# A change to a kernel

A Trainium2 kernel in raw Bass. Each change is traced through the code before it is run; then its result is given, and at the end why.

## The inputs

From the reference program:

~~~python
D_MODEL = 1024
BATCH = 1
SEQ = 256
DEPTH = 2
D_RNN = D_MODEL
RG_HEADS = 4
RG_BLOCK = D_RNN // RG_HEADS
RG_CONV_WIDTH = 4
RG_C = 8.0
D_CONV = D_MODEL
CONV_KERNEL = 31
D_FF = D_MODEL * 7 // 2
N_EXPERTS = 8
TOP_K = 2
D_FF_EXPERT = D_MODEL * 7 // 2
RMS_EPS = 1e-6
LN_EPS = 1e-5
kernel_name = "hybrid_rglru_conformer_moe_trunk"
_drawn_inputs = setup_inputs
def setup_inputs(seed: int = 0) -> dict:
    key = jax.random.key(seed)
    ks = jax.random.split(key, 32)
    f32 = jnp.float32
    n_even = (DEPTH + 1) // 2
    n_odd = DEPTH // 2
    def nrm(k, shape, fan_in):
        return jax.random.normal(k, shape, f32) * (fan_in ** -0.5)
    def small(k, shape, scale=0.02):
        return jax.random.normal(k, shape, f32) * scale
    u = jax.random.uniform(ks[11], (n_even, D_RNN), f32, minval=0.9, maxval=0.999)
    rec_lambda = jnp.log(u) - jnp.log1p(-u)
    return {
        "x": jax.random.normal(ks[0], (BATCH, SEQ, D_MODEL), f32),
        "norm_mix": 1.0 + small(ks[1], (DEPTH, D_MODEL)),
        "norm_ffn": 1.0 + small(ks[2], (DEPTH, D_MODEL)),
        "norm_out": 1.0 + small(ks[3], (D_MODEL,)),
        "rec_w_in": nrm(ks[4], (n_even, D_MODEL, 2 * D_RNN), D_MODEL),
        "rec_conv_w": nrm(ks[5], (n_even, RG_CONV_WIDTH, D_RNN), RG_CONV_WIDTH),
        "rec_conv_b": small(ks[6], (n_even, D_RNN)),
        "rec_gate_a_w": nrm(ks[7], (n_even, RG_HEADS, RG_BLOCK, RG_BLOCK), RG_BLOCK),
        "rec_gate_a_b": small(ks[8], (n_even, RG_HEADS, RG_BLOCK)),
        "rec_gate_x_w": nrm(ks[9], (n_even, RG_HEADS, RG_BLOCK, RG_BLOCK), RG_BLOCK),
        "rec_gate_x_b": small(ks[10], (n_even, RG_HEADS, RG_BLOCK)),
        "rec_lambda": rec_lambda,
        "rec_w_out": nrm(ks[12], (n_even, D_RNN, D_MODEL), D_RNN),
        "ffn_w_gate_up": nrm(ks[13], (n_even, D_MODEL, 2 * D_FF), D_MODEL),
        "ffn_w_down": nrm(ks[14], (n_even, D_FF, D_MODEL), D_FF),
        "cnv_w_pw1": nrm(ks[15], (n_odd, D_MODEL, 2 * D_CONV), D_MODEL),
        "cnv_b_pw1": small(ks[16], (n_odd, 2 * D_CONV)),
        "cnv_dw_w": nrm(ks[17], (n_odd, CONV_KERNEL, D_CONV), CONV_KERNEL),
        "cnv_dw_b": small(ks[18], (n_odd, D_CONV)),
        "cnv_ln_g": 1.0 + small(ks[19], (n_odd, D_CONV)),
        "cnv_ln_b": small(ks[20], (n_odd, D_CONV)),
        "cnv_w_pw2": nrm(ks[21], (n_odd, D_CONV, D_MODEL), D_CONV),
        "cnv_b_pw2": small(ks[22], (n_odd, D_MODEL)),
        "moe_router": nrm(ks[23], (n_odd, D_MODEL, N_EXPERTS), D_MODEL),
        "moe_w_gate_up": nrm(ks[24], (n_odd, N_EXPERTS, D_MODEL, 2 * D_FF_EXPERT), D_MODEL),
        "moe_w_down": nrm(ks[25], (n_odd, N_EXPERTS, D_FF_EXPERT, D_MODEL), D_FF_EXPERT),
    }
def setup_inputs(seed=0):
    import zlib
    import numpy as np
    out = dict(_drawn_inputs(seed))
    spreads = {}
    factors = {'norm_out': 27.07,
     'rec_gate_a_b': 8.0,
     'rec_gate_x_b': 8.0,
     'cnv_ln_b': 2.967,
     'cnv_b_pw1': 3.46,
     'cnv_dw_b': 2.718,
     'cnv_ln_g': 2.818}
    for name, (base, spread) in spreads.items():
        noise = np.random.default_rng([zlib.crc32(name.encode()), seed]).standard_normal(out[name].shape)
        drawn = base * np.exp(spread * noise) if base else spread * noise
        out[name] = __import__('jax').numpy.asarray(drawn.astype(out[name].dtype))
    for name, factor in factors.items():
        out[name] = (out[name] * factor).astype(out[name].dtype)
    return out
~~~

## The kernel

This version passes the check below. Parts that the changes do not touch are left out, as marked.

~~~python
import concourse.bass as bass
from concourse import mybir
from contextlib import ExitStack
F32 = mybir.dt.float32
F32R = mybir.dt.float32r
I32 = mybir.dt.int32
ACT = mybir.ActivationFunctionType
ALU = mybir.AluOpType
AX = mybir.AxisListType
P = 128
D = 1024
SEQ = 256
TT = SEQ // P
KT = D // P
FF = D * 7 // 2
NC = 512
NB = FF // NC
HEADS = 4
NE = 8
# ... lines 20 to 23 left out
RAW = 6
PARTS = 3
UNIT = 2048
BLOCK_UNITS = 6
EXPERT_UNITS = NB * BLOCK_UNITS
V_MIX, V_FFN, V_CW, V_CB, V_GA, V_GX, V_LAM = 0, 2, 4, 8, 9, 10, 11
# ... lines 30 to 35 left out
U_FFN = 14
U_PW1 = U_FFN + EXPERT_UNITS
# ... lines 38 to 45 stand in the diff
        def sem(name):
            return ctx.enter_context(nc.semaphore(name))
# ... lines 48 to 52 left out
        res = sb("res", [P, TT, D])
# ... lines 54 to 62 left out
        with ExitStack() as s:
# ... lines 64 to 66 left out
            rtmp = sb("rtmp", [P, KT, SEQ], F32, s)
# ... lines 68 to 72 left out
            rg = sb("rg", [P, KT, SEQ], F32, s)
            ig = sb("ig", [P, KT, SEQ], F32, s)
            root = sb("root", [P, KT, SEQ], F32, s)
            sp = sb("sp", [P, 8, KT], F32, s)
        with ExitStack() as s:
            normed_f = sb("normed_f", [P, TT, D], F32, s)
# ... lines 79 to 84 left out
            xs_hi = sb("xs_hi", [P, TT, D], F32R, s)
            xs_lo = sb("xs_lo", [P, TT, D], F32R, s)
            xe_hi = sb("xe_hi", [P, KT, P], F32R, s)
            xe_lo = sb("xe_lo", [P, KT, P], F32R, s)
            pick = sb("pick", [P, TT, P], F32R, s)
            place_e = sb("place_e", [P, TT, P], F32R, s)
            with ExitStack() as s2:
                routed_t = sb("routed_t", [P, 4, NC], F32, s2)
            ye_hi = sb("ye_hi", [P, D], F32R, s)
            ye_lo = sb("ye_lo", [P, D], F32R, s)
            zeros = sb("zeros", [P, NC], F32R, s)
            iota = sb("iota", [P, 2 * P], F32, s)
            earlier = sb("earlier", [P, NE, NE], F32, s)
            upper = sb("upper", [P, P], F32, s)
            ones = sb("ones", [P, P], F32, s)
# ... lines 100 to 103 left out
            chosen = sb("chosen", [P, TT, NE], F32, s)
            gate = sb("gate", [P, TT, NE], F32, s)
            slot = sb("slot", [P, TT, NE + 1], F32, s)
            small = sb("small", [P, 8], F32, s)
            most = sb("most", [P, 1], I32, s)
        with ExitStack() as s:
            normed_c = sb("normed_c", [P, TT, D], F32, s)
# ... lines 111 to 113 left out
            dw = sb("dw", [P, KT, SEQ], F32, s)
            sq = sb("sq", [P, KT, SEQ], F32, s)
# ... lines 116 to 124 left out
        ps = ctx.enter_context(nc.psum_tensor("ps", [P, 8, NC], F32))
        unit_landed = [sem(f"unit_landed{i}") for i in range(RAW)]
        hi_ready, lo_ready, units_used = sem("hi_ready"), sem("lo_ready"), sem("units_used")
# ... lines 128 to 134 left out
        dve_step = sem("dve_step")
# ... lines 136 to 139 left out
        y_out, r_out, i_out, gated = sem("y_out"), sem("r_out"), sem("i_out"), sem("gated")
        lam_exp, lam_ready, tau_ready, root_ready = sem("lam_exp"), sem("lam_ready"), sem("tau_ready"), sem("root_ready")
        decay_ready = sem("decay_ready")
        lam_neg = sem("lam_neg")
        z_ready, z_hi_r, z_lo_r = sem("z_ready"), sem("z_hi_r"), sem("z_lo_r")
        res_ready = sem("res_ready")
        f_sil, f_hid, f_t, f_hthi, f_htlo = (sem(n) for n in ("f_sil", "f_hid", "f_t", "f_hthi", "f_htlo"))
        c_sig, c_u = sem("c_sig"), sem("c_u")
        diag_ready, diag_used, dw_done = sem("diag_ready"), sem("diag_used"), sem("dw_done")
        mean_t, centred, sq_ready, var_t, lnv_ready, lnr_ready, ln_done, silu_c = (sem(n) for n in (
# ... lines 150 to 152 left out
        xs_ready, xs_hi_r, xs_lo_r, xr_t, xr_out = sem("xs_ready"), sem("xs_hi_r"), sem("xs_lo_r"), sem("xr_t"), sem("xr_out")
        router_landed, router_ready, logit_rows_r = sem("router_landed"), sem("router_ready"), sem("logit_rows_r")
        logits_t, ranked, counted, exp_l, pick_r, pick_t, place_r = (sem(n) for n in (
            "logits_t", "ranked", "counted", "exp_l", "pick_r", "pick_t", "place_r"))
        lmax_r, most_r = sem("lmax_r"), sem("most_r")
        gathered, xe_hi_r, xe_lo_r = sem("gathered"), sem("xe_hi_r"), sem("xe_lo_r")
        m_sil, m_hid, m_t, m_hthi, m_htlo = (sem(n) for n in (
            "m_sil", "m_hid", "m_t", "m_hthi", "m_htlo"))
        ye_hi_r, ye_lo_r, scattered, added = (sem(n) for n in (
# ... lines 162 to 168 left out
        def half(mat, kh, col):
            return tile4(mat[kh * NC:(kh + 1) * NC, col:col + NC])
        rec_units = ([half(A["rec_w_in"][0], kh, D + g * NC) for g in range(2) for kh in range(2)]
                     + [half(A["rec_w_in"][0], kh, 0) for kh in range(2)]
                     + [A[n][0].rearrange("h (k p) j -> p (h k) j", p=P) for n in ("rec_gate_a_w", "rec_gate_x_w")]
# ... lines 174 to 180 stand in the diff
        moe_gu = A["moe_w_gate_up"][0]
        moe_dn = A["moe_w_down"][0].rearrange("e f n -> (e f) n")
        @block.sync
        def _(sp_):
            sp_.dma_start(res[:, 0, :], A["x"][0][0:P, :]).then_inc(x_landed, 16)
            sp_.dma_start(res[:, 1, :], A["x"][0][P:SEQ, :]).then_inc(x_landed, 16)
            def load(base, src, rounds=0):
                slot_n = base % RAW
                if base >= RAW:
                    sp_.wait_ge(lo_ready, base - (RAW - 1) + RAW * rounds)
# ... lines 191 to 274 left out
        def _(act):
# ... lines 276 to 278 left out
            def link(ins):
                steps[0] += 1
                ins.then_inc(act_step, 1)
                act.wait_ge(act_step, steps[0])
            def split_hi(base, rounds=0):
                slot_n, part = base % RAW, base % PARTS
                act.wait_ge(unit_landed[slot_n], 16 * (base // RAW + 1) + 16 * rounds)
                if base >= PARTS:
                    act.wait_ge(units_used, base - (PARTS - 1) + RAW * rounds)
                nc.scalar.activation(w_hi[:, part, :], raw[:, slot_n, :], ACT.Copy).then_inc(hi_ready, 1)
# ... lines 289 to 293 left out
            def norm_square(n, keep):
                for c in range(2):
                    if n:
                        act.wait_ge(res_ready, 2 * (n - 1) + c + 1)
# ... lines 298 to 300 left out
            def norm_hi(n, vrow):
                act.wait_ge(colv_ready, 1)
                for k in range(KT):
                    act.wait_ge(norm_t, 4 * n + k // 2 + 1)
# ... lines 305 to 313 stand in the diff
            def x_evac(g):
                act.wait_ge(units_used, 2 * g + 2)
                b = 4 - 4 * g
                nc.scalar.activation(xpad[:, 4 * g:4 * g + 4, REC_TAPS - 1:], ps[:, b:b + 4, 0:SEQ], ACT.Copy).then_inc(x_out, 1)
            def xc_round(g):
                act.wait_ge(conv_done, g + 1)
                nc.scalar.activation(xc_hi[:, 4 * g:4 * g + 4, :], xc[:, 4 * g:4 * g + 4, :], ACT.Copy).then_inc(xc_hi_r, 1)
            def y_evac(g, used):
                act.wait_ge(units_used, used)
# ... lines 323 to 334 left out
            split_hi(7)
            y_evac(0, 6)
            split_hi(8)
# ... lines 338 to 358 stand in the diff
            split_hi(12)
            act.wait_ge(z_ready, 2)
# ... lines 361 to 369 stand in the diff
                    nc.scalar.activation(sil[:, t, :], ps[:, 2 * t, :], ACT.Silu, scale=rstd[:, t:t + 1]).then_inc(f_sil, 1)
            def round_hidden(j):
                for t in range(TT):
                    act.wait_ge(f_t, TT * j + t + 1)
                    nc.scalar.activation(ht_hi[:, t, :, :], ps[:, 2 * t + 1, :].rearrange("p (q n) -> p q n", q=4),
                                         ACT.Copy).then_inc(f_hthi, 1)
# ... lines 376 to 388 left out
            split_hi(U_PW1), split_hi(U_PW1 + 1)
            norm_square(2, normed_c)
            split_hi(U_PW1 + 2)
# ... lines 392 to 407 stand in the diff
                    n = k * PE_TAPS + i
                    if n >= 4:
# ... lines 410 to 421 stand in the diff
                    g = k // 4
                    s = slice(4 * g, 4 * g + 4)
                    act.wait_ge(silu_c, k + 1)
                    nc.scalar.activation(z_hi[:, s, :], act_c[:, s, :], ACT.Copy).then_inc(cz_hi, 1)
            split_hi(U_PW2 + 3)
            act.wait_ge(res_ready, 5)
            half_squares(0, normed_f)
            act.wait_ge(res_ready, 6)
            act.dma_start(grow[:, :], A["norm_ffn"][1:2, :].broadcast_to([P, D])).then_inc(late_landed, 16)
            half_squares(1, normed_f)
# ... lines 432 to 452 stand in the diff
                        act.wait_ge(m_hid, s0 + s)
                    nc.scalar.activation(sil[:, 0, :], ps[:, 0, :], ACT.Silu).then_inc(m_sil, 1)
                def round_hidden(s):
                    act.wait_ge(m_t, s0 + 1 + s)
                    nc.scalar.activation(ht_hi[:, 0, :, :].rearrange("p q n -> p (q n)"), ps[:, 2, :],
                                         ACT.Copy).then_inc(m_hthi, 1)
                def round_output(e, used):
                    act.wait_ge(units_used, used)
                    nc.scalar.activation(ye_hi[:, :], ps[:, 4:6, :].rearrange("p b n -> p (b n)"), ACT.Copy).then_inc(ye_hi_r, 1)
                def keep_place(e, scattered_before):
                    if scattered_before is not None:
                        act.wait_ge(scattered, scattered_before)
                    act.wait_ge(pick_t, e + 1 + p * (NE + 1))
                    nc.scalar.activation(place_e[:, :, :].rearrange("p t n -> p (t n)"), ps[:, 3, 0:TT * P],
                                         ACT.Copy).then_inc(place_r, 1)
# ... lines 468 to 486 left out
                keep_place(0, None)
                with act.Fori(2, NB) as j:
                    step(0, j)
                tokens_in(1)
# ... lines 491 to 504 stand in the diff
            with act.If(crowd > P):
                expert_pass(1, N_UNITS)
            act.wait_ge(moe_over, 1)
            act.dma_start(grow[:, :], A["norm_out"].rearrange("(o n) -> o n", o=1).broadcast_to([P, D])).then_inc(gout_landed, 16)
# ... lines 509 to 511 left out
        def _(dve):
            steps = [0]
            def link(ins):
                steps[0] += 1
                ins.then_inc(dve_step, 1)
                dve.wait_ge(dve_step, steps[0])
            def split_lo(base, rounds=0):
                slot_n, part = base % RAW, base % PARTS
                dve.wait_ge(hi_ready, base + 1 + RAW * rounds)
                nc.vector.tensor_tensor(w_lo[:, part, :], raw[:, slot_n, :], w_hi[:, part, :].bitcast(F32),
                                        ALU.subtract).then_inc(lo_ready, 1)
            def mean_square(n):
                dve.wait_ge(squares, 2 * TT * (n + 1))
                nc.vector.scalar_tensor_tensor(out=var[:], in0=ss[:, 0, :], scalar=RMS_EPS, in1=ss[:, 1, :],
                                               op0=ALU.add, op1=ALU.add).then_inc(var_ready, 1)
            def norm_scale(n, keep):
                mean_square(n)
                dve.wait_ge(rstd_ready, n + 1)
                for c in range(2):
                    s = slice(c * NC, (c + 1) * NC)
                    for t in range(TT):
                        ins = nc.vector.tensor_scalar(keep[:, t, s], res[:, t, s], rstd[:, t:t + 1], None, ALU.mult)
                    ins.then_inc(normed_ready, 1)
# ... lines 535 to 592 left out
            link(nc.vector.scalar_tensor_tensor(out=sp[:, 6, :], in0=acc, scalar=2.0, in1=sp[:, 5, :],
                                                op0=ALU.mult, op1=ALU.add))
            nc.vector.tensor_scalar(sp[:, 7, :], sp[:, 6, :], 4.0, None, ALU.mult)
            nc.vector.tensor_scalar(sp[:, 0, :], sp[:, 6, :], -8.0, None, ALU.mult).then_inc(lam_ready, 1)
            split_lo(9), split_lo(10)
# ... lines 598 to 616 stand in the diff
                    dve.wait_ge(units_used, used - 1 + c)
                    for t in range(TT):
                        s = slice(c * NC, (c + 1) * NC)
                        ins = nc.vector.tensor_tensor(res[:, t, s], res[:, t, s], ps[:, bank + 2 * t + c, :], ALU.add)
# ... lines 621 to 628 stand in the diff
            ins.then_inc(router_ready, 1)
            def hidden_block(j, up_done):
                dve.wait_ge(units_used, up_done)
                for t in range(TT):
                    dve.wait_ge(f_sil, TT * j + t + 1)
                    nc.vector.scalar_tensor_tensor(out=hid[:, t, :], in0=ps[:, 2 * t + 1, :], scalar=rstd[:, t:t + 1],
                                                   in1=sil[:, t, :], op0=ALU.mult, op1=ALU.mult).then_inc(f_hid, 1)
            def rest_hidden(j):
                for t in range(TT):
                    dve.wait_ge(f_hthi, TT * j + t + 1)
                    nc.vector.tensor_tensor(ht_lo[:, t, :, :].rearrange("p q n -> p (q n)"), ps[:, 2 * t + 1, :],
                                            ht_hi[:, t, :, :].bitcast(F32).rearrange("p q n -> p (q n)"),
                                            ALU.subtract).then_inc(f_htlo, 1)
            split_lo(U_FFN + 3)
            dve.wait_ge(rstd_ready, 2)
            with dve.Fori(1, NB) as j:
# ... lines 645 to 649 left out
                for k in range(3, 6):
                    split_lo(first + k, j)
            split_lo(U_PW1 - 2), split_lo(U_PW1 - 1)
            hidden_block(NB - 1, U_PW1 - 2)
# ... lines 654 to 666 stand in the diff
                    nc.vector.scalar_tensor_tensor(
                        out=upad[:, k, DW_TAPS - 1:], in0=ps[:, 4 + i, 0:SEQ],
                        scalar=colv[:, k, V_PW:V_PW + 1], in1=sig[:, i, :], op0=ALU.add, op1=ALU.mult).then_inc(c_u, 1)
# ... lines 670 to 680 left out
            def join_taps(g):
                for k in range(4 * g, 4 * g + 4):
                    dve.wait_ge(diag_used, (k + 1) * PE_TAPS)
                    nc.vector.tensor_tensor(dw[:, k, :], dw[:, k, :], ps[:, k % 4, 0:SEQ], ALU.add).then_inc(dw_done, 1)
# ... lines 685 to 702 left out
            for g in range(2):
                s = slice(4 * g, 4 * g + 4)
                nc.vector.tensor_tensor(dw[:, s, :], dw[:, s, :], ps[:, 4:5, 0:SEQ].broadcast_to([P, 4, SEQ]),
                                        ALU.subtract).then_inc(centred, 1)
            for g in range(2):
                dve.wait_ge(sq_ready, g + 1)
                nc.vector.tensor_reduce(sq_sum[:, g, :], sq[:, 4 * g:4 * g + 4, :].rearrange("p k n -> p n k"),
                                        AX.X, ALU.add).then_inc(sq_sum_ready, 1)
            dve.wait_ge(var_t, 1)
            nc.vector.tensor_scalar(ln_var[:], ps[:, 5, 0:TT], LN_EPS, None, ALU.add).then_inc(lnv_ready, 1)
            dve.wait_ge(lnr_ready, 1)
            for t in range(TT):
# ... lines 715 to 723 stand in the diff
                dve.wait_ge(cz_hi, g + 1)
                nc.vector.tensor_tensor(z_lo[:, s, :], act_c[:, s, :], z_hi[:, s, :].bitcast(F32), ALU.subtract).then_inc(cz_lo, 1)
            split_lo(U_PW2 + 3)
# ... lines 727 to 731 left out
            mean_square(3)
            dve.wait_ge(rstd_ready, 4)
            dve.wait_ge(late_landed, 32)
# ... lines 735 to 743 stand in the diff
                ins = nc.vector.tensor_scalar(logit[:, t, :], ps[:, 1, t * NE:(t + 1) * NE], rstd[:, t:t + 1], None, ALU.mult)
            link(ins)
            for t in range(TT):
                other = logit[:, t:t + 1, :].broadcast_to([P, NE, NE])
# ... lines 748 to 754 left out
            link(nc.vector.tensor_tensor(cmp_gt[:, :, :, :].rearrange("p t a b -> p (t a b)"),
                                         cmp_gt[:, :, :, :].rearrange("p t a b -> p (t a b)"),
                                         cmp_eq[:, :, :, :].rearrange("p t a b -> p (t a b)"), ALU.add))
            link(nc.vector.tensor_reduce(rank[:, :, :].rearrange("p t e -> p (t e)"),
                                         cmp_gt[:, :, :, :].rearrange("p t a b -> p (t a) b"), AX.X, ALU.add))
            nc.vector.tensor_scalar(chosen[:, :, :], rank[:, :, :], 1.5, None, ALU.is_lt).then_inc(ranked, 1)
# ... lines 761 to 782 stand in the diff
                    for t in range(TT):
                        ins = nc.vector.tensor_scalar(pick[:, t, :], iota[:, p * P:(p + 1) * P],
# ... lines 785 to 795 stand in the diff
                    nc.vector.tensor_tensor(hid[:, 0, :], sil[:, 0, :], ps[:, 1, :], ALU.mult).then_inc(m_hid, 1)
                def rest_hidden(s):
                    dve.wait_ge(m_hthi, s0 + 1 + s)
                    nc.vector.tensor_tensor(ht_lo[:, 0, :, :].rearrange("p q n -> p (q n)"), ps[:, 2, :],
# ... lines 800 to 812 stand in the diff
                    for k in (0, 1):
                        split_lo(first - 2 + k, s)
                    if output_of_last:
                        rest_output(e - 1)
# ... lines 817 to 821 left out
                    for k in (4, 5):
                        split_lo(first - 2 + k, s)
                    hidden(s, first + 2 + RAW * s)
# ... lines 825 to 830 stand in the diff
                split_lo(first + 3)
                hidden(0, first + 4)
# ... lines 833 to 839 left out
                with dve.Fori(1, NE) as e:
                    step(e, 0)
                    step(e, 1, output_of_last=True)
                    make_pick(e + 1)
                    with dve.Fori(2, NB) as j:
# ... lines 845 to 855 stand in the diff
            with dve.If(crowd > P):
                expert_pass(1, N_UNITS)
            nc.vector.memset(small[:, 7:8], 0.0).then_inc(moe_over, 1)
# ... lines 859 to 861 left out
            for t in range(TT):
                nc.vector.scalar_tensor_tensor(out=normed_f[:, t, :], in0=res[:, t, :], scalar=rstd[:, t:t + 1],
                                               in1=grow[:, :], op0=ALU.mult, op1=ALU.mult).then_inc(out_ready, 1)
        @block.tensor
        def _(pe):
# ... lines 867 to 880 left out
            def channel_major(u0, banks, xt, fresh=None):
                for kh in range(2):
                    if fresh is not None:
                        pe.wait_ge(xt_lo_ready, fresh + 4 * (kh + 1))
                    u = u0 + kh
                    pe.wait_ge(lo_ready, u + 1)
                    q = u % PARTS
                    for nt in range(4):
                        for k in range(4):
                            c = slice(k * NC + nt * P, k * NC + nt * P + P)
                            ins = passes(ps[:, banks + nt, 0:SEQ], (w_hi[:, q, c], w_lo[:, q, c]),
                                         (xt[0][:, 4 * kh + k, :], xt[1][:, 4 * kh + k, :]),
                                         start=(kh == 0 and k == 0), stop=(kh == 1 and k == 3))
                    ins.then_inc(units_used, 1)
# ... lines 895 to 914 left out
            xt = (xt_hi, xt_lo)
# ... lines 916 to 966 left out
            def ffn_down(j, base, rounds=0, first=False):
                for c in range(2):
# ... lines 969 to 975 left out
                    ins.then_inc(units_used, 1)
# ... lines 977 to 987 left out
            ffn_down(NB - 1, U_PW1 - 2)
# ... lines 989 to 999 stand in the diff
                pe.wait_ge(c_u, k + 1)
                if k >= 4:
                    pe.wait_ge(dw_done, k - 3)
                for i in range(PE_TAPS):
                    n = k * PE_TAPS + i
                    pe.wait_ge(diag_ready, n + 1)
                    nc.tensor.matmul(ps[:, k % 4, 0:SEQ], diag[:, n % 4, :], upad[:, k, i:i + SEQ],
                                     start=(i == 0), stop=(i == PE_TAPS - 1)).then_inc(diag_used, 1)
# ... lines 1008 to 1032 left out
            ins.then_inc(logits_t, 1)
            pe.wait_ge(ranked, 1)
            nc.tensor.matmul(ps[:, 6, 0:NE], upper[:], chosen[:, 0, :], start=True, stop=True)
            nc.tensor.matmul(ps[:, 6, NE:2 * NE], ones[:], chosen[:, 0, :], start=True, stop=False)
            nc.tensor.matmul(ps[:, 6, NE:2 * NE], upper[:], chosen[:, 1, :], start=False, stop=True)
            nc.tensor.matmul(ps[:, 7, 0:NE], ones[:], chosen[:, 0, :], start=True, stop=False)
# ... lines 1039 to 1049 stand in the diff
                            ins = project(ps[:, bank, :], (xe_hi[:, kk, :], xe_lo[:, kk, :]), q, k,
                                          start=(kk == 0), stop=(kk == KT - 1), loose=False)
                        ins.then_inc(units_used, 1)
# ... lines 1053 to 1055 left out
                def down(s, base, rounds=0):
                    pe.wait_ge(m_htlo, s0 + 1 + s)
                    for c in range(2):
# ... lines 1059 to 1062 left out
                        ins.then_inc(units_used, 1)
                def gather(n):
                    pe.wait_ge(pick_r, n + 1 + p * (NE + 1))
                    for k in range(KT):
                        dst = ps[:, 6 + k // 4, (k % 4) * P:(k % 4 + 1) * P]
                        for t in range(TT):
# ... lines 1069 to 1084 stand in the diff
                                         skip_group_check=True)
                def step(e, j, scatter_last=False):
                    s = NB * e + j
                    pe.wait_ge(m_sil, s0 + s)
# ... lines 1089 to 1107 stand in the diff
                pe.wait_ge(place_r, n0 + 1)
                gather(1)
# ... lines 1110 to 1131 stand in the diff
            pe.wait_ge(most_r, 1)
            crowd = pe.value_load(most[0:1, 0:1], min_val=0, max_val=SEQ)
# ... lines 1134 to 1157 left out
~~~

## The check

Each version is built for the chip and then run in the instruction-level simulator with its race detector on. The run must end, and the outputs must be finite and agree with the reference within bounds. A version can fail by a data race, a semaphore race, a deadlock, NaN or inf, wrong values, a read of memory that it has not written, or a refusal by the build. The simulator fills memory that was never written with NaN and refuses most reads of bytes that still belong to an earlier tile. The race detector takes semaphore waits and drains, with what follows from them, as order. Queue order serves between TensorE's matmuls and transposes, except in the row-tile case below; on another engine it does not order a compute instruction's write after an earlier compute instruction's read, whatever the distance. It also counts as data races, when nothing orders them, two engines on one PSUM bank and 32-partition quadrant, reads included; two matmuls from different row tiles of one tiling mode into one bank and quadrant; and two Pool instructions in which different Q7 cores both read or both write the same 16 partitions, the cores being counted from each operand's start partition. A wait on an engine's compute instruction covers its earlier compute instructions. Most reads of SBUF or PSUM bytes last written under another tensor's name are refused, padding included.

## Change 1, to the kernel above

~~~diff
--- before.py
+++ after.py
@@ -38,8 +38,9 @@
 U_PW2 = U_PW1 + 8
 U_MOE = U_PW2 + 4
 N_UNITS = U_MOE + NE * EXPERT_UNITS
-TURN_BANKS = ((0, 1, 2, 3), (0, 2, 1, 3), (0, 1, 2, 3))
-PE_TAPS = 13
+TURN_BANKS = ((0, 1, 2, 3), (0, 2, 1, 3), (4, 6, 5, 7))
+LAST_BANKS = (6, 0)
+PE_TAPS = 14
 def build(nc, A, out):
     ctx = ExitStack()
     with ctx:
@@ -174,7 +175,7 @@
                      + [half(A["rec_w_in"][0], kh, NC) for kh in range(2)]
                      + [half(A["rec_w_out"][0], kh, g * NC) for kh in range(2) for g in range(2)])
         conv_units = ([half(A["cnv_w_pw1"][0], kh, side * D + g * NC)
-                       for g in range(2) for side in range(2) for kh in range(2)]
+                       for g in range(2) for side in (1, 0) for kh in range(2)]
                       + [half(A["cnv_w_pw2"][0], kh, g * NC) for kh in range(2) for g in range(2)])
         ffn_gu = A["ffn_w_gate_up"][0]
         ffn_dn = A["ffn_w_down"][0]
@@ -305,9 +306,9 @@
                     nc.scalar.activation(xt_hi[:, k, :], ps[:, TURN_BANKS[n][k // 2], (k % 2) * SEQ:(k % 2 + 1) * SEQ], ACT.Copy,
                                          scale=colv[:, k, vrow:vrow + 1]).then_inc(xt_hi_ready, 1)
             norm_square(0, normed)
-            split_hi(0), split_hi(1)
+            split_hi(0)
             norm_hi(0, V_MIX)
-            split_hi(2)
+            split_hi(1), split_hi(2)
             act.wait_ge(lam_neg, 1)
             nc.scalar.activation(sp[:, 1, :], sp[:, 0, :], ACT.Exp).then_inc(lam_exp, 1)
             split_hi(3)
@@ -338,21 +339,23 @@
             act.wait_ge(units_used, U_GATES + 1)
             gate_evac(0, rg, 0, V_GA, r_out)
             gate_evac(1, rg, 0, V_GA, r_out)
-            act.wait_ge(lam_ready, 1)
-            act.wait_ge(r_out, KT)
-            for k in range(KT):
-                nc.scalar.activation(rtmp[:, k, :], rg[:, k, :], ACT.Exp, scale=sp[:, 0, k:k + 1]).then_inc(decay_ready, 1)
             split_hi(9)
             act.wait_ge(units_used, U_GATES + 2)
             gate_evac(0, ig, 4, V_GX, i_out)
             gate_evac(1, ig, 4, V_GX, i_out)
-            for k in range(KT):
-                nc.scalar.activation(rg[:, k, :], rg[:, k, :], ACT.Tanh, scale=sp[:, 7, k:k + 1]).then_inc(tau_ready, 1)
+            split_hi(10)
+            act.wait_ge(lam_ready, 1)
+            act.wait_ge(r_out, KT)
             for g in range(2):
                 s = slice(4 * g, 4 * g + 4)
+                for k in range(4 * g, 4 * g + 4):
+                    nc.scalar.activation(rtmp[:, k, :], rg[:, k, :], ACT.Exp, scale=sp[:, 0, k:k + 1]).then_inc(decay_ready, 1)
+                for k in range(4 * g, 4 * g + 4):
+                    nc.scalar.activation(rg[:, k, :], rg[:, k, :], ACT.Tanh, scale=sp[:, 7, k:k + 1]).then_inc(tau_ready, 1)
                 act.wait_ge(tau_ready, 4 * g + 4)
                 nc.scalar.activation(root[:, s, :], rg[:, s, :], ACT.Sqrt).then_inc(root_ready, 1)
-                split_hi(10 + g)
+                if g == 0:
+                    split_hi(11)
             act.wait_ge(z_ready, 1)
             nc.scalar.activation(xc_hi[:, 0:4, :], yb[:, 0:4, :], ACT.Copy).then_inc(z_hi_r, 1)
             y_evac(1, U_Y1 + 2)
@@ -361,9 +364,9 @@
             nc.scalar.activation(xc_hi[:, 4:8, :], yb[:, 4:8, :], ACT.Copy).then_inc(z_hi_r, 1)
             split_hi(13)
             split_hi(14), split_hi(15)
+            norm_hi(1, V_FFN)
             norm_square(1, normed_f)
             split_hi(16)
-            norm_hi(1, V_FFN)
             def silu_gates(j, gate_done):
                 act.wait_ge(units_used, gate_done)
                 for t in range(TT):
@@ -392,16 +395,14 @@
             act.dma_start(bias_row[:, :], A["cnv_b_pw2"][0:1, :].broadcast_to([P, D])).then_inc(late_landed, 16)
             norm_hi(2, V_MIX + 1)
             split_hi(U_PW1 + 3)
-            for i in (4, 5):
-                split_hi(U_PW1 + i)
             for g in range(2):
-                act.wait_ge(units_used, U_PW1 + 4 * g + 4)
+                act.wait_ge(units_used, U_PW1 + 4 * g + 2)
                 for i in range(4):
                     if g:
                         act.wait_ge(c_u, i + 1)
                     nc.scalar.activation(sig[:, i, :], ps[:, i, 0:SEQ], ACT.Sigmoid,
                                          bias=colv[:, 4 * g + i, V_PW + 1:V_PW + 2]).then_inc(c_sig, 1)
-                for u in ((U_PW1 + 6, U_PW1 + 7, U_PW2, U_PW2 + 1) if g == 0 else (U_PW2 + 2,)):
+                for u in range(U_PW1 + 4 + 4 * g, U_PW1 + 8 + 4 * g - g):
                     split_hi(u)
             for k in range(KT):
                 for i in range(PE_TAPS):
@@ -410,12 +411,12 @@
                         act.wait_ge(diag_used, n - 3)
                     nc.scalar.activation(diag[:, n % 4, :], ident[:], ACT.Copy,
                                          scale=colv[:, k, V_DW + i:V_DW + i + 1]).then_inc(diag_ready, 1)
-            act.wait_ge(centred, 2)
             for g in range(2):
                 s = slice(4 * g, 4 * g + 4)
+                act.wait_ge(centred, g + 1)
                 nc.scalar.activation(sq[:, s, :], dw[:, s, :], ACT.Square).then_inc(sq_ready, 1)
             for k in range(KT):
-                act.wait_ge(ln_done, k // 4 + 1)
+                act.wait_ge(ln_done, k // 2 + 1)
                 nc.scalar.activation(act_c[:, k, :], sq[:, k, :], ACT.Silu, scale=colv[:, k, V_LNG:V_LNG + 1],
                                      bias=colv[:, k, V_LNB:V_LNB + 1]).then_inc(silu_c, 1)
                 if k % 4 == 3:
@@ -432,21 +433,24 @@
             for b in range(4):
                 act.wait_ge(xr_t, b + 1)
                 nc.scalar.activation(routed_t[:, b, :], ps[:, 4 + b, :], ACT.Copy).then_inc(xr_out, 1)
-            for t in range(TT):
-                act.wait_ge(xs_ready, t + 1)
-                nc.scalar.activation(xs_hi[:, t, :], normed_f[:, t, :], ACT.Copy).then_inc(xs_hi_r, 1)
+            act.wait_ge(xs_ready, 1)
+            nc.scalar.activation(xs_hi[:, 0, :], normed_f[:, 0, :], ACT.Copy).then_inc(xs_hi_r, 1)
             act.wait_ge(logits_t, 1)
             nc.scalar.activation(logit_rows[:, :], ps[0:NE, 0, 0:SEQ], ACT.Copy).then_inc(logit_rows_r, 1)
+            act.wait_ge(xs_ready, 2)
+            nc.scalar.activation(xs_hi[:, 1, :], normed_f[:, 1, :], ACT.Copy).then_inc(xs_hi_r, 1)
             act.wait_ge(lmax_r, 1)
             nc.scalar.activation(gate[:, :, :], gate[:, :, :], ACT.Exp).then_inc(exp_l, 1)
             def expert_pass(p, first):
                 n0, s0 = p * NE, p * NE * NB
+                y0, a0 = p * (NE + 1), p * TT * (NE + 1)
                 def tokens_in(n):
-                    act.wait_ge(gathered, n + 1 + p * (NE + 1))
                     if not isinstance(n, int) or n > 0:
                         act.wait_ge(units_used, RAW * (NB * n - 1) + first + 2)
-                    nc.scalar.activation(xe_hi[:, :, :].rearrange("p k n -> p (k n)"),
-                                         ps[:, 6:8, :].rearrange("p b n -> p (b n)"), ACT.Copy).then_inc(xe_hi_r, 1)
+                    for h in range(2):
+                        act.wait_ge(gathered, 2 * n + h + 1 + 2 * p * (NE + 1))
+                        nc.scalar.activation(xe_hi[:, 4 * h:4 * h + 4, :].rearrange("p k n -> p (k n)"),
+                                             ps[:, 6 + h, :], ACT.Copy).then_inc(xe_hi_r, 1)
                 def silu(s, gate_done):
                     act.wait_ge(units_used, gate_done)
                     if not isinstance(s, int):
@@ -491,14 +495,17 @@
                 with act.Fori(1, NE) as e:
                     step(e, 0)
                     step(e, 1, output_of_last=True)
-                    keep_place(e, TT * (n0 + e))
+                    keep_place(e, a0 + TT * e)
                     with act.Fori(2, NB) as j:
                         step(e, j)
                     tokens_in(e + 1)
                 last = first + NE * EXPERT_UNITS - 2
-                split_hi(last), split_hi(last + 1)
+                split_hi(last)
                 round_hidden(NE * NB - 1)
-                round_output(NE - 1, last + 2)
+                split_hi(last + 1)
+                for c in range(2):
+                    act.wait_ge(units_used, last + 1 + c)
+                    nc.scalar.activation(ye_hi[:, c * NC:(c + 1) * NC], ps[:, 4 + c, :], ACT.Copy).then_inc(ye_hi_r, 1)
             expert_pass(0, U_MOE)
             act.wait_ge(most_r, 1)
             crowd = act.value_load(most[0:1, 0:1], min_val=0, max_val=SEQ)
@@ -598,19 +605,19 @@
             for g in range(2):
                 s = slice(4 * g, 4 * g + 4)
                 dve.wait_ge(decay_ready, 4 * g + 4)
+                dve.wait_ge(gated, g + 1)
+                link(nc.vector.scalar_tensor_tensor(out=ig[:, s, :], in0=rtmp[:, s, :], scalar=1.0, in1=ig[:, s, :],
+                                                    op0=ALU.add, op1=ALU.mult))
                 dve.wait_ge(root_ready, g + 1)
-                link(nc.vector.scalar_tensor_tensor(out=root[:, s, :], in0=rtmp[:, s, :], scalar=1.0, in1=root[:, s, :],
-                                                    op0=ALU.add, op1=ALU.mult))
-                dve.wait_ge(gated, g + 1)
                 link(nc.vector.tensor_tensor(root[:, s, :], root[:, s, :], ig[:, s, :], ALU.mult))
                 for k in range(4 * g, 4 * g + 4):
                     ins = nc.vector.tensor_tensor_scan(rg[:, k, :], rtmp[:, k, :], root[:, k, :], 0.0, ALU.mult, ALU.add)
                 link(ins)
                 dve.wait_ge(y_out, g + 1)
                 nc.vector.tensor_tensor(yb[:, s, :], yb[:, s, :], rg[:, s, :], ALU.mult).then_inc(z_ready, 1)
-                split_lo(11 + g)
                 dve.wait_ge(z_hi_r, g + 1)
                 nc.vector.tensor_tensor(xc_lo[:, s, :], yb[:, s, :], xc_hi[:, s, :].bitcast(F32), ALU.subtract).then_inc(z_lo_r, 1)
+                split_lo(11 + g)
             split_lo(13), split_lo(14), split_lo(15)
             def add_residual(used, bank):
                 for c in range(2):
@@ -621,8 +628,8 @@
                     ins.then_inc(res_ready, 1)
             add_residual(U_FFN, 4)
             norm_lo(1, V_FFN)
+            mean_square(1)
             split_lo(16)
-            mean_square(1)
             dve.wait_ge(router_landed, 16)
             for e in range(NE):
                 ins = nc.vector.tensor_tensor(router[:, :, e], router[:, :, e], colv[:, :, V_FFN + 1], ALU.mult)
@@ -654,13 +661,13 @@
             rest_hidden(NB - 1)
             split_lo(U_PW1)
             add_residual(U_PW1, 4)
+            norm_scale(2, normed_c)
             split_lo(U_PW1 + 1)
-            norm_scale(2, normed_c)
-            split_lo(U_PW1 + 2)
             norm_lo(2, V_MIX + 1)
-            split_lo(U_PW1 + 3)
-            split_lo(U_PW1 + 4), split_lo(U_PW1 + 5)
+            for i in range(2, 6):
+                split_lo(U_PW1 + i)
             def glu(g):
+                dve.wait_ge(units_used, U_PW1 + 4 * g + 4)
                 for i in range(4):
                     k = 4 * g + i
                     dve.wait_ge(c_sig, k + 1)
@@ -715,9 +722,9 @@
                 ins = nc.vector.tensor_scalar(spread[:, t, :], ident[:], ln_rstd[:, t:t + 1], float(D), ALU.mult, ALU.mult)
             ins.then_inc(spread_r, 1)
             dve.wait_ge(lnb_t, 1)
-            for g in range(2):
-                s = slice(4 * g, 4 * g + 4)
-                nc.vector.tensor_tensor(sq[:, s, :], dw[:, s, :], ps[:, 6:7, 0:SEQ].broadcast_to([P, 4, SEQ]),
+            for k in range(0, KT, 2):
+                s = slice(k, k + 2)
+                nc.vector.tensor_tensor(sq[:, s, :], dw[:, s, :], ps[:, 6:7, 0:SEQ].broadcast_to([P, 2, SEQ]),
                                         ALU.mult).then_inc(ln_done, 1)
             for g in range(2):
                 s = slice(4 * g, 4 * g + 4)
@@ -735,9 +742,6 @@
             for t in range(TT):
                 nc.vector.scalar_tensor_tensor(out=normed_f[:, t, :], in0=res[:, t, :], scalar=rstd[:, t:t + 1],
                                                in1=grow[:, :], op0=ALU.mult, op1=ALU.mult).then_inc(xs_ready, 1)
-            for t in range(TT):
-                dve.wait_ge(xs_hi_r, t + 1)
-                nc.vector.tensor_tensor(xs_lo[:, t, :], normed_f[:, t, :], xs_hi[:, t, :].bitcast(F32), ALU.subtract).then_inc(xs_lo_r, 1)
             dve.wait_ge(consts, 9)
             dve.wait_ge(logits_t, 2)
             for t in range(TT):
@@ -761,22 +765,27 @@
             link(nc.vector.tensor_reduce(small[:, 0:TT], logit[:, :, :], AX.X, ALU.max))
             nc.vector.tensor_tensor(gate[:, :, :], logit[:, :, :], small[:, 0:TT].unsqueeze(2).broadcast_to([P, TT, NE]),
                                     ALU.subtract).then_inc(lmax_r, 1)
+            for t in range(TT):
+                dve.wait_ge(xs_hi_r, t + 1)
+                nc.vector.tensor_tensor(xs_lo[:, t, :], normed_f[:, t, :], xs_hi[:, t, :].bitcast(F32), ALU.subtract).then_inc(xs_lo_r, 1)
             link(nc.vector.memset(slot[:, :, NE:NE + 1], -1.0))
             dve.wait_ge(counted, 1)
             link(nc.vector.tensor_scalar(slot[:, :, 0:NE], ps[:, 6, 0:TT * NE].rearrange("p (t e) -> p t e", t=TT), 1.0, None, ALU.add))
             link(nc.vector.tensor_tensor(slot[:, :, 0:NE], slot[:, :, 0:NE], chosen[:, :, :], ALU.mult))
             link(nc.vector.tensor_scalar(slot[:, :, 0:NE], slot[:, :, 0:NE], 1.0, None, ALU.subtract))
-            dve.wait_ge(exp_l, 1)
-            dve.wait_ge(ranked, 1)
-            link(nc.vector.tensor_tensor(gate[:, :, :], gate[:, :, :], chosen[:, :, :], ALU.mult))
-            link(nc.vector.tensor_reduce(small[:, 2:2 + TT], gate[:, :, :], AX.X, ALU.add))
-            link(nc.vector.reciprocal(small[:, 4:4 + TT], small[:, 2:2 + TT]))
-            link(nc.vector.tensor_tensor(gate[:, :, :], gate[:, :, :],
-                                         small[:, 4:4 + TT].unsqueeze(2).broadcast_to([P, TT, NE]), ALU.mult))
-            link(nc.vector.tensor_reduce(small[:, 6:7], ps[:, 7, 0:NE], AX.X, ALU.max))
-            nc.vector.tensor_copy(most[:, :], small[:, 6:7]).then_inc(most_r, 1)
+            def softmax():
+                dve.wait_ge(exp_l, 1)
+                dve.wait_ge(ranked, 1)
+                link(nc.vector.tensor_tensor(gate[:, :, :], gate[:, :, :], chosen[:, :, :], ALU.mult))
+                link(nc.vector.tensor_reduce(small[:, 2:2 + TT], gate[:, :, :], AX.X, ALU.add))
+                link(nc.vector.reciprocal(small[:, 4:4 + TT], small[:, 2:2 + TT]))
+                link(nc.vector.tensor_tensor(gate[:, :, :], gate[:, :, :],
+                                             small[:, 4:4 + TT].unsqueeze(2).broadcast_to([P, TT, NE]), ALU.mult))
+                link(nc.vector.tensor_reduce(small[:, 6:7], ps[:, 7, 0:NE], AX.X, ALU.max))
+                nc.vector.tensor_copy(most[:, :], small[:, 6:7]).then_inc(most_r, 1)
             def expert_pass(p, first):
                 n0, s0 = p * NE, p * NE * NB
+                y0, a0 = p * (NE + 1), p * TT * (NE + 1)
                 def make_pick(n):
                     if not isinstance(n, int):
                         dve.wait_ge(pick_t, n + p * (NE + 1))
@@ -785,11 +794,11 @@
                                                       slot[:, t, bass.ds(n, 1)], None, ALU.is_equal)
                     ins.then_inc(pick_r, 1)
                 def tokens_in(n):
-                    dve.wait_ge(xe_hi_r, n + 1 + p * (NE + 1))
-                    nc.vector.tensor_tensor(xe_lo[:, :, :].rearrange("p k n -> p (k n)"),
-                                            ps[:, 6:8, :].rearrange("p b n -> p (b n)"),
-                                            xe_hi[:, :, :].bitcast(F32).rearrange("p k n -> p (k n)"),
-                                            ALU.subtract).then_inc(xe_lo_r, 1)
+                    for h in range(2):
+                        dve.wait_ge(xe_hi_r, 2 * n + h + 1 + 2 * p * (NE + 1))
+                        nc.vector.tensor_tensor(xe_lo[:, 4 * h:4 * h + 4, :].rearrange("p k n -> p (k n)"), ps[:, 6 + h, :],
+                                                xe_hi[:, 4 * h:4 * h + 4, :].bitcast(F32).rearrange("p k n -> p (k n)"),
+                                                ALU.subtract).then_inc(xe_lo_r, 1)
                 def hidden(s, up_done):
                     dve.wait_ge(m_sil, s0 + 1 + s)
                     dve.wait_ge(units_used, up_done)
@@ -800,13 +809,13 @@
                                             ht_hi[:, 0, :, :].bitcast(F32).rearrange("p q n -> p (q n)"),
                                             ALU.subtract).then_inc(m_htlo, 1)
                 def rest_output(e):
-                    dve.wait_ge(ye_hi_r, n0 + 1 + e)
+                    dve.wait_ge(ye_hi_r, y0 + 1 + e)
                     nc.vector.tensor_tensor(ye_lo[:, :], ps[:, 4:6, :].rearrange("p b n -> p (b n)"), ye_hi[:, :].bitcast(F32),
                                             ALU.subtract).then_inc(ye_lo_r, 1)
-                def add_output(e, t, bank=6):
-                    dve.wait_ge(scattered, TT * (n0 + e) + t + 1)
+                def add_output(e, t):
+                    dve.wait_ge(scattered, a0 + TT * e + t + 1)
                     nc.vector.scalar_tensor_tensor(
-                        out=res[:, t, :], in0=ps[:, bank:bank + 2, :].rearrange("p b n -> p (b n)"),
+                        out=res[:, t, :], in0=ps[:, 6:8, :].rearrange("p b n -> p (b n)"),
                         scalar=gate[:, t, bass.ds(e, 1)], in1=res[:, t, :], op0=ALU.mult, op1=ALU.add).then_inc(added, 1)
                 def step(e, j, output_of_last=False):
                     s = NB * e + j
@@ -825,6 +834,8 @@
                     if output_of_last:
                         add_output(e - 1, 1)
                 make_pick(0)
+                if p == 0:
+                    softmax()
                 for k in range(PARTS):
                     split_lo(first + k)
                 tokens_in(0)
@@ -845,11 +856,20 @@
                         step(e, j)
                     tokens_in(e + 1)
                 last = first + NE * EXPERT_UNITS - 2
-                split_lo(last), split_lo(last + 1)
+                split_lo(last)
                 rest_hidden(NE * NB - 1)
-                rest_output(NE - 1)
-                add_output(NE - 1, 0)
-                add_output(NE - 1, 1, bank=0)
+                split_lo(last + 1)
+                for c in range(2):
+                    s = slice(c * NC, (c + 1) * NC)
+                    dve.wait_ge(ye_hi_r, y0 + NE + c)
+                    nc.vector.tensor_tensor(ye_lo[:, s], ps[:, 4 + c, :], ye_hi[:, s].bitcast(F32), ALU.subtract).then_inc(ye_lo_r, 1)
+                for c in range(2):
+                    s = slice(c * NC, (c + 1) * NC)
+                    for t in range(TT):
+                        dve.wait_ge(scattered, a0 + TT * (NE - 1 + c) + t + 1)
+                        nc.vector.scalar_tensor_tensor(
+                            out=res[:, t, s], in0=ps[:, LAST_BANKS[t] + c, :], scalar=gate[:, t, NE - 1:NE],
+                            in1=res[:, t, s], op0=ALU.mult, op1=ALU.add).then_inc(added, 1)
             expert_pass(0, U_MOE)
             dve.wait_ge(most_r, 1)
             crowd = dve.value_load(most[0:1, 0:1], min_val=0, max_val=SEQ)
@@ -989,11 +1009,11 @@
             turn_tokens(normed_c, normed_ready, 2, TURN_BANKS[2], norm_t)
             for g in range(2):
                 if g:
+                    pe.wait_ge(c_sig, 4)
+                channel_major(U_PW1 + 4 * g, 0, xt, fresh=None if g else 2 * KT)
+                if g:
                     pe.wait_ge(c_u, 4)
-                else:
-                    pe.wait_ge(res_ready, 4)
-                channel_major(U_PW1 + 4 * g, 4, xt, fresh=None if g else 2 * KT)
-                channel_major(U_PW1 + 4 * g + 2, 0, xt)
+                channel_major(U_PW1 + 4 * g + 2, 4, xt)
             pe.wait_ge(consts, 5)
             pe.wait_ge(c_sig, KT)
             for k in range(KT):
@@ -1039,11 +1059,14 @@
             nc.tensor.matmul(ps[:, 7, 0:NE], ones[:], chosen[:, 1, :], start=False, stop=True).then_inc(counted, 1)
             def expert_pass(p, first):
                 n0, s0 = p * NE, p * NE * NB
+                y0, a0 = p * (NE + 1), p * TT * (NE + 1)
                 def weights(base, rounds=0):
                     pe.wait_ge(lo_ready, base + 1 + RAW * rounds)
                     return base % PARTS
-                def gate_or_up(bank, base, rounds=0):
+                def gate_or_up(bank, base, rounds=0, tokens=None):
                     for kh in range(2):
+                        if tokens is not None:
+                            pe.wait_ge(xe_lo_r, tokens + kh)
                         q = weights(base + kh, rounds)
                         for k in range(4):
                             kk = 4 * kh + k
@@ -1069,16 +1092,19 @@
                             for part, x in enumerate((xs_hi, xs_lo)):
                                 ins = nc.tensor.matmul(dst, x[:, t, k * P:(k + 1) * P], pick[:, t, :],
                                                        start=(t == 0 and part == 0), stop=(t == TT - 1 and part == 1))
-                    ins.then_inc(gathered, 1)
+                        if k % 4 == 3:
+                            ins.then_inc(gathered, 1)
                     for t in range(TT):
                         ins = nc.tensor.transpose(ps[:, 3, t * P:(t + 1) * P], pick[:, t, :].bitcast(F32), ident[:])
                     ins.then_inc(pick_t, 1)
-                def scatter(t, bank=6):
-                    for c in range(2):
-                        for part, y in enumerate((ye_hi, ye_lo)):
-                            ins = nc.tensor.matmul(ps[:, bank + c, :], place_e[:, t, :], y[:, c * NC:(c + 1) * NC],
-                                                   start=(part == 0), stop=(part == 1))
-                    ins.then_inc(scattered, 1)
+                def scatter_half(t, c, bank):
+                    for part, y in enumerate((ye_hi, ye_lo)):
+                        ins = nc.tensor.matmul(ps[:, bank + c, :], place_e[:, t, :], y[:, c * NC:(c + 1) * NC],
+                                               start=(part == 0), stop=(part == 1))
+                    return ins
+                def scatter(t):
+                    scatter_half(t, 0, 6)
+                    scatter_half(t, 1, 6).then_inc(scattered, 1)
                 def open_output():
                     for c in range(2):
                         nc.tensor.matmul(ps[:, 4 + c, :], zeros[:, 0:P], zeros[:, :], start=True, stop=False,
@@ -1089,19 +1115,18 @@
                     gate_or_up(0, first - 2, s)
                     if scatter_last:
                         pe.wait_ge(place_r, n0 + e)
-                        pe.wait_ge(ye_lo_r, n0 + e)
+                        pe.wait_ge(ye_lo_r, y0 + e)
                         scatter(0)
                     turn(s - 1)
                     gate_or_up(1, first, s)
                     if scatter_last:
-                        pe.wait_ge(added, TT * (n0 + e) - 1)
+                        pe.wait_ge(added, a0 + TT * e - 1)
                         scatter(1)
                         open_output()
                     down(s - 1, first + 2, s)
                 gather(0)
-                pe.wait_ge(xe_lo_r, 1 + p * (NE + 1))
                 open_output()
-                gate_or_up(0, first)
+                gate_or_up(0, first, tokens=1 + 2 * p * (NE + 1))
                 gate_or_up(1, first + 2)
                 with pe.Fori(1, 2) as j:
                     step(0, j)
@@ -1110,22 +1135,23 @@
                 with pe.Fori(2, NB) as j:
                     step(0, j)
                 with pe.Fori(1, NE) as e:
-                    pe.wait_ge(xe_lo_r, e + 1 + p * (NE + 1))
+                    pe.wait_ge(xe_lo_r, 2 * e + 2 + 2 * p * (NE + 1))
                     step(e, 0)
                     step(e, 1, scatter_last=True)
                     pe.wait_ge(place_r, n0 + e + 1)
-                    pe.wait_ge(added, TT * (n0 + e))
+                    pe.wait_ge(added, a0 + TT * e)
                     gather(e + 1)
                     with pe.Fori(2, NB) as j:
                         step(e, j)
                 last = first + NE * EXPERT_UNITS - 2
                 turn(NE * NB - 1)
                 down(NE * NB - 1, last)
-                pe.wait_ge(xe_lo_r, (p + 1) * (NE + 1))
-                pe.wait_ge(ye_lo_r, n0 + NE)
-                scatter(0)
-                scatter(1, bank=0)
-                pe.wait_ge(added, TT * (n0 + NE))
+                pe.wait_ge(xe_lo_r, 2 * (p + 1) * (NE + 1))
+                for c in range(2):
+                    pe.wait_ge(ye_lo_r, y0 + NE + c)
+                    for t in range(TT):
+                        scatter_half(t, c, LAST_BANKS[t]).then_inc(scattered, 1)
+                pe.wait_ge(added, a0 + TT * (NE + 1))
             pe.wait_ge(xs_lo_r, TT)
             pe.wait_ge(consts, 9)
             expert_pass(0, U_MOE)
~~~

### Trace

1. Hunks in order.
- Constants: `TURN_BANKS[2]` becomes (4,6,5,7), `LAST_BANKS` is new, `PE_TAPS` goes 13 to 14.
- `conv_units`: sides load as (1, 0).
- ACT start: `split_hi(1)` moves behind `norm_hi(0, …)`.
- ACT gates: Exp, Tanh and Sqrt run per group of four k over `rg`, `rtmp`, `root`; `split_hi(10)` and `split_hi(11)` move.
- ACT `norm_hi(1, …)` moves before `norm_square(1, …)`.
- ACT convolution: sigmoid waits, split ranges, `centred` and `ln_done` thresholds.
- ACT MoE: `xs_hi` interleaves with `logit_rows`; `tokens_in` in halves; bases `y0`, `a0`; last output in halves.
- DVE gates: product order through `ig`; `split_lo(11 + g)` moves. Small moves of `mean_square(1)` and `norm_scale(2, …)`; `glu` gains a wait; `ln_done` is incremented four times.
- DVE MoE: `xs_lo` later; `softmax()` becomes a function called after `make_pick(0)`; halves for tokens and last output.
- PE: pointwise banks 0 then 4, halved `gathered`, `scatter_half`, new totals.

2. Pointwise convolution. PE writes side 1 to banks 0-3 and side 0 to 4-7. Sigmoid waits `U_PW1 + 4 * g + 2`, that is, after the two units of side 1. `glu` waits `+ 4`. For g=1, PE waits `c_sig` 4 before banks 0-3 and `c_u` 4 before banks 4-7. The turn results in banks 4-7 are read by ACT and DVE; `fresh` = 16 makes PE wait `xt_lo_ready` 20 and then 24 before banks 4-7 are rewritten. The residual reads of banks 4-7 precede `norm_scale(2, …)` on DVE, whose `normed_ready` gates the turn. The banks are ordered.

3. Can the conv splits lock up? ACT splits U_PW1+4..7 after the first sigmoids, then U_PW1+8..10. `split_hi(U_PW1+5)` needs `units_used` U_PW1+3; PE reaches unit U_PW1+2 with no `c_u` wait at g=0. DVE splits through +5 before `glu(0)`, which needs only unit +3 used. No cycle shows. The DVE splits that follow `glu` are left out.

4. Layer norm: `range(0, KT, 2)` gives four increments, and ACT waits `k // 2 + 1` = 1,1,2,2,3,3,4,4, matching two k per increment. `centred` g+1 covers exactly `dw[:, s, :]`. Those close.

5. RG-LRU on ACT. Exp reads `rg[:, k, :]` for k=0..3 and then Tanh writes `rg[:, k, :]` for k=0..3. What orders the Tanh write of k=0 after the Exp read of k=0? Between them stand only the other Exps; `act.wait_ge(tau_ready, …)` comes after the Tanhs. Queue order on ACT does not order a write after an earlier read for this detector. In the earlier text the gate evacuations stood between these loops, and their bodies are left out, so whether a wait there ordered the pair cannot be seen. In the new text no line stands between the two loops. This is a suspected race on `rg`.

6. DVE there: `gated` g+1 is waited, then `ig` is updated in place, linked, and `root_ready` is waited before `root` is multiplied. Algebra: (1 + a)·(gated ig)·root is the same product. Each step is linked, so values hold.

7. Counts per expert pass. `gathered`, `xe_hi_r`, `xe_lo_r`: nine token sets of two, 18. PE waits `2 * e + 2 + 18p` at expert e: e=1 needs 4, sets 0 and 1 done; e=7 needs 16. The last wait is `2 * (p + 1) * 9` = 18 at p=0. `ye_hi_r`: experts 0..6 give 7, the last gives 2, total 9 = `NE + 1`, matching `y0`. `scattered`: 14 + 4 = 18, matching `a0`. `added`: 14 + 4 = 18, and PE's final `a0 + TT * (NE + 1)` is 18. For e=1, `a0 + TT * e - 1` = 1, the first add of expert 0. All agree.

8. Last output. `down` increments after c=0 (bank 4) and c=1 (bank 5). ACT reads bank 4 at `last + 1` while PE works on the next column half. The scatters go to bank 6 and bank 0 for c=0, and 7 and 1 for c=1, each written once. Readers of banks 0 and 1 were passed before `m_htlo` of the last step; readers of 6 and 7 by the 18 wait. `ye_hi` is rewritten after ACT's `keep_place(7, a0 + 14)`, so expert 6's scatters are complete. `split_hi(last + 1)` waits `units_used` `last - 1`, met by the first half of down(54). No hang.

9. Token halves: `gathered` fires at k=3 with bank 6 complete and k=7 with bank 7 complete; ACT reads bank 6 while PE writes bank 7, different banks. For later n, the `units_used` wait stands before `xe_hi` is overwritten. Ordered.

10. The moved `softmax()`. It holds `link(nc.vector.tensor_reduce(small[:, 6:7], ps[:, 7, 0:NE], …))`, a DVE read of bank 7, the column totals PE wrote before `counted`. At p=0 DVE now runs `make_pick(0)`, whose last instruction does `ins.then_inc(pick_r, 1)`, and only afterwards `softmax()`. PE runs `pe.wait_ge(xs_lo_r, TT)`, `pe.wait_ge(consts, 9)`, then `gather(0)`, whose wait is `pick_r` 1. Its loop with k=4..7 takes `dst = ps[:, 6 + k // 4, …]` = bank 7.

11. Does anything else hold PE back from bank 7? `xs_lo_r` 2 is incremented before the slot work, so earlier than `softmax()`. `pick_r` 1 precedes it too. `most_r`, which follows the bank-7 read, is waited by PE only after `expert_pass(0, U_MOE)`. Inside `gather` there is no wait between k=3 and k=4. Nothing orders the read against the write. Previously the block stood before the definition of `make_pick`, so `pick_r` covered the reduce as an earlier instruction of DVE.

12. What happens in time: DVE needs four linked operations, starting after `exp_l`, before the reduce; PE issues 16 matmuls into bank 6 and then writes bank 7. Overlap or overwriting is possible. Overwritten columns 0..7 would give gathered activations in place of counts, so `most` and `crowd` would also be unreliable. The bank rule of the Trainium skill's PSUM page, semaphore-guard by bank × quadrant, is broken as well.

13. Does the bank-6 reader stay safe? The `slot` computation reads bank 6 before `make_pick(0)`, so `pick_r` closes it. Only bank 7 lost its cover. `gate` is first used by `add_output`, after `softmax()` on DVE with links, so its values are ready.

14. Weighing: counts and convolution banks hold. The unordered bank-7 read against `gather(0)` follows from printed lines on every schedule; the `rg` pair of step 5 would be met earlier and is the same kind. A data race is the forecast.

Verdict before the run: it fails with a data race (chance of passing: 4 in 100).

### Result

The version failed with a data race.

~~~text
PsumBankConflict: PSUM bank conflict (core 0): DVE READ(ps) and the earlier PE WRITE(ps) both use PSUM bank 7, partitions 0-31, and nothing orders them: the earlier instruction is PE instruction #2353 and engine DVE is only synchronized with PE instructions through #2333.
Prior Instruction I-4949 :  PE Matmult out=[dt.float32@ps_set+3584:[[4096, 128], [1, 128]]] in=[dt.float32r@pick_set+128:[[256, 128], [1, 128]], dt.float32r@xs_lo_set+1536:[[2048, 128], [1, 128]]] start_tensor_calc=False stop_tensor_calc=True tile_size=(128, 128) tile_position=(0, 0) 
Current Instruction I-2346 : DVE TensorReduce wait:S[dve_step]>=88 out=[dt.float32@small_set+6:[[8, 128], [1, 1]]] in=[dt.float32@ps_set+3584:[[4096, 128], [1, 8]]] op=AluOpType.max axis=AxisListType.X  update:S[dve_step]++1
  Fi
~~~

## Trying a fix

Steps 10 to 12 found this fault. PE #2353, writing `xs_lo` against `pick` into bank 7, is `gather(0)`; the TensorReduce reading `ps_set+3584` stands in `softmax()`, after `pick_r`. DVE is synchronized only through PE #2333. Reduce and copy must precede `make_pick(0)`. Step 5's unordered `rg` pair also needs a wait.

~~~diff
--- before.py
+++ after.py
@@ -351,4 +351,5 @@
                 for k in range(4 * g, 4 * g + 4):
                     nc.scalar.activation(rtmp[:, k, :], rg[:, k, :], ACT.Exp, scale=sp[:, 0, k:k + 1]).then_inc(decay_ready, 1)
+                act.wait_ge(decay_ready, 4 * g + 4)
                 for k in range(4 * g, 4 * g + 4):
                     nc.scalar.activation(rg[:, k, :], rg[:, k, :], ACT.Tanh, scale=sp[:, 7, k:k + 1]).then_inc(tau_ready, 1)
@@ -774,4 +775,6 @@
             link(nc.vector.tensor_tensor(slot[:, :, 0:NE], slot[:, :, 0:NE], chosen[:, :, :], ALU.mult))
             link(nc.vector.tensor_scalar(slot[:, :, 0:NE], slot[:, :, 0:NE], 1.0, None, ALU.subtract))
+            link(nc.vector.tensor_reduce(small[:, 6:7], ps[:, 7, 0:NE], AX.X, ALU.max))
+            nc.vector.tensor_copy(most[:, :], small[:, 6:7]).then_inc(most_r, 1)
             def softmax():
                 dve.wait_ge(exp_l, 1)
@@ -782,6 +785,4 @@
                 link(nc.vector.tensor_tensor(gate[:, :, :], gate[:, :, :],
                                              small[:, 4:4 + TT].unsqueeze(2).broadcast_to([P, TT, NE]), ALU.mult))
-                link(nc.vector.tensor_reduce(small[:, 6:7], ps[:, 7, 0:NE], AX.X, ALU.max))
-                nc.vector.tensor_copy(most[:, :], small[:, 6:7]).then_inc(most_r, 1)
             def expert_pass(p, first):
                 n0, s0 = p * NE, p * NE * NB
~~~

The bank-7 reduce now follows `counted` and is linked before `make_pick(0)`, so `pick_r` covers it before PE gathers. The rest of `softmax()` reads no PSUM and stays moved. `most_r` still rises once, after `most` is written. The added `decay_ready` wait counts Exps already issued, so it cannot lock up. The halved token and output counts agree; a hidden fault beyond this point, or in left-out lines, remains the risk. Chance of passing: 81 in 100.

The patched version passed the check.

The pass confirms that the bank-7 race is gone and no hidden fault showed; the patched version was not run on a chip. The early reduce cures it, giving up only its and the copy's overlap with `gather(0)`. A PE wait on `most_r` before that gather would also do, but holds it for all of `softmax()`. So "must precede" is too strong, and the copy, which reads only `small`, did not have to move. "also needs a wait" is not borne out: the failing run had passed the `rg` loops unreported. The `decay_ready` wait, never tested alone, is order beyond the reported fault.

## Why change 1 failed

The deciding rule is the check's: two engines on one PSUM bank and quadrant need an order, reads included. The PSUM page of the Trainium skill supports it for trn2. Before the change the reduce stood ahead of `make_pick(0)`, so `pick_r` covered it. On a chip a collision ends in status 1004 with mostly wrong reads, and an earlier overwrite would put activations where `crowd` expects counts; this was not run there.

The trace in hindsight. Steps 10 and 11 decided it, and their wait list for PE holds.

Step 14 is false in "the `rg` pair of step 5 would be met earlier": the reported fault is the bank-7 pair, which lies in a later stage. The race that step 5 suspected was thus not borne out by the failing run, which had no wait between those loops. The printed lines do not show why, and the result says nothing of a chip. The patched version adds a wait there, so its pass cannot settle the pair.

Whether `expert_pass(1, N_UNITS)` ran is not shown, so the pass need not cover its waits.

To carry over. When a block that reads PSUM is moved behind an instruction whose semaphore releases another engine, list every wait that engine passes before it next reads or writes that bank and quadrant, and check that at least one of them, directly or through another engine, follows the moved read.
